# A change to a kernel

A Trainium2 kernel in Tile. Each change is traced through the code before it is run; then its result is given, and at the end why.

## The inputs

From the reference program:

~~~python
D_MODEL = 1024
BATCH = 1
SEQ = 2048
DEPTH = 1
HEAD_DIM = 64
MIX_WIDTH = D_MODEL
FOX_HEADS = (MIX_WIDTH // 2) // HEAD_DIM
SWA_Q_HEADS = (MIX_WIDTH // 2) // HEAD_DIM
SWA_KV_HEADS = 2
SWA_GROUP = SWA_Q_HEADS // SWA_KV_HEADS
WINDOW = 128
Q_BLOCK = 128
ROPE_THETA = 10000.0
RMS_EPS = 1e-6
FOX_W = FOX_HEADS * HEAD_DIM
SWA_W = SWA_Q_HEADS * HEAD_DIM
SWA_KV_W = SWA_KV_HEADS * HEAD_DIM
IN_SIZES = (FOX_W, FOX_W, FOX_W, FOX_HEADS, FOX_W, SWA_W, SWA_KV_W, SWA_KV_W, SWA_W)
IN_WIDTH = FOX_W * 4 + FOX_HEADS + SWA_W * 2 + SWA_KV_W * 2
kernel_name = "hybrid_fox_swa_sink_parallel_heads"
_drawn_inputs = setup_inputs
def setup_inputs(seed: int = 0) -> dict:
    key = jax.random.key(seed)
    ks = jax.random.split(key, 12)
    x = jax.random.normal(ks[0], (BATCH, SEQ, D_MODEL), jnp.float32)
    c = jax.random.normal(ks[1], (BATCH, D_MODEL), jnp.float32)
    positions = jnp.broadcast_to(jnp.arange(SEQ, dtype=jnp.int32)[None, :], (BATCH, SEQ))
    w_ada = jax.random.normal(ks[2], (DEPTH, D_MODEL, 3 * D_MODEL), jnp.float32) * (0.5 * D_MODEL ** -0.5)
    b_ada = jax.random.normal(ks[3], (DEPTH, 3 * D_MODEL), jnp.float32) * 0.02
    g_pre = 1.0 + 0.1 * jax.random.normal(ks[4], (DEPTH, D_MODEL), jnp.float32)
    w_in = jax.random.normal(ks[5], (DEPTH, D_MODEL, IN_WIDTH), jnp.float32) * D_MODEL ** -0.5
    b_fgate = jax.random.uniform(ks[6], (DEPTH, FOX_HEADS), jnp.float32, 1.0, 4.0)
    sinks = jax.random.normal(ks[7], (DEPTH, SWA_Q_HEADS), jnp.float32)
    w_out = jax.random.normal(ks[8], (DEPTH, MIX_WIDTH, D_MODEL), jnp.float32) * MIX_WIDTH ** -0.5
    g_post = 1.0 + 0.1 * jax.random.normal(ks[9], (DEPTH, D_MODEL), jnp.float32)
    return {"x": x, "c": c, "positions": positions, "w_ada": w_ada, "b_ada": b_ada,
            "g_pre": g_pre, "w_in": w_in, "b_fgate": b_fgate, "sinks": sinks,
            "w_out": w_out, "g_post": g_post}
def setup_inputs(seed=0):
    import zlib
    import numpy as np
    out = dict(_drawn_inputs(seed))
    spreads = {}
    factors = {'sinks': 8.0}
    for name, (base, spread) in spreads.items():
        noise = np.random.default_rng([zlib.crc32(name.encode()), seed]).standard_normal(out[name].shape)
        drawn = base * np.exp(spread * noise) if base else spread * noise
        out[name] = __import__('jax').numpy.asarray(drawn.astype(out[name].dtype))
    for name, factor in factors.items():
        out[name] = (out[name] * factor).astype(out[name].dtype)
    return out
~~~

## The kernel

This version passes the check below. Parts that the changes do not touch are left out, as marked.

~~~python
import math
from contextlib import ExitStack
import concourse.bass as bass
import concourse.tile as tile
from concourse import mybir
from concourse.bass_isa import ReduceOp
from concourse.masks import make_identity
from concourse._compat import with_exitstack
F32 = mybir.dt.float32
F16 = mybir.dt.float16
BF16 = mybir.dt.bfloat16
I16 = mybir.dt.int16
# ... lines 13 to 15 left out
AX = mybir.AxisListType
P = 128
S = 2048
D = 1024
KT = D // P
NB = S // P
CH = 512
NCH = S // CH
HALF = 1024
EPS = 1e-6
PS_SCALE = 2.0 ** -25
NEG = -1.0e30
LOWEST = -3.0e38
VB = P + 8
# ... lines 30 to 34 left out
TWO_PI = 2.0 * math.pi
OFF_QA, OFF_KA, OFF_VA, OFF_FA, OFF_ZA = 0, 512, 1024, 1536, 1544
OFF_QB, OFF_KB, OFF_VB, OFF_ZB = 2056, 2568, 2696, 2824
# ... lines 38 to 54 left out
):
    nc = tc.nc
    V, A, G, PE, SP = nc.vector, nc.scalar, nc.gpsimd, nc.tensor, nc.sync
    xs, os_ = x[0], out[0]
    w_ada0, w_in0, w_out0 = w_ada[0], w_in[0], w_out[0]
# ... lines 60 to 63 left out
    ps_bk = bkx.enter_context(tc.tile_pool(name="ps_bk", bufs=1, space=PSUM, reuse_waits="tile"))
    psx = ExitStack()
    ps_x = psx.enter_context(tc.tile_pool(name="ps_x", bufs=3, space=PSUM, reuse_waits="tile"))
    const = ctx.enter_context(tc.tile_pool(name="const", bufs=1))
# ... lines 68 to 73 left out
    def pow2_floor(dst, src, bits_tag):
        t = sm(1, bits_tag)
        V.tensor_scalar(t[:], src, 1.0e-30, None, op0=ALU.max)
        V.tensor_scalar(dst.bitcast(I32), t[:].bitcast(I32), 0x7F800000, None, op0=ALU.bitwise_and)
    def rsqrt_mean(dst, ss, n, eng=None):
        for _ in rsqrt_parts(dst, ss, n, eng=eng):
            pass
    def rsqrt_parts(dst, ss, n, more=None, eng=None):
# ... lines 82 to 112 left out
    hlate = ctx.enter_context(tc.tile_pool(name="hlate", bufs=1))
    hpool = hpx.enter_context(tc.tile_pool(name="hpool", bufs=1))
    wpool = right.enter_context(tc.tile_pool(name="wpool", bufs=2, side="right"))
# ... lines 116 to 118 left out
    def early_pool(name, bufs):
        return early.enter_context(tc.tile_pool(name=name, bufs=bufs, side="right", reuse_waits="tile"))
    xin, hst, vbw = early_pool("xin", 4), early_pool("hst", 3), early_pool("vbw", 1)
# ... lines 122 to 124 left out
    hT = [(hpool if i < 2 else hlate).tile([P, 2, KT, CH], F16, name=f"hT{i}") for i in range(NCH)]
    cosT = swc.tile([P, S], F32, name="cosT")
    sinT = swc.tile([P, S], F32, name="sinT")
# ... lines 128 to 135 stand in the diff
    identb = const.tile([P, P], BF16, name="identb")
    identh = const.tile([P, P], F16, name="identh")
    dmaskT = const.tile([P, P], BF16, name="dmaskT")
    lift = const.tile([P, 1], F32, name="lift")
    mhalf = const.tile([P, 1], F32, name="mhalf")
    pfl = const.tile([P, 1], F32, name="pfl")
    csum = const.tile([P, 8, NB], F32, name="csum")
    dmask = const.tile([P, P], BF16, name="dmask")
    triu = const.tile([P, P], F32, name="triu")
    ones = const.tile([P, P], F32, name="ones")
    sil = const.tile([P, KT], F32, name="sil")
    kf = const.tile([P, 1], F32, name="kf")
    mxs = const.tile([P, 3], F32, name="mxs")
    bfg = const.tile([P, 8], F32, name="bfg")
    snk = const.tile([P, 8], F32, name="snk")
# ... lines 151 to 154 left out
    def kappa(pw, name):
        kap = const.tile([P, 1], F32, name=f"kap_{name}")
        V.tensor_scalar(kap[:], pw[:], pH[:], 0.125, op0=ALU.mult, op1=ALU.mult)
        return kap
    bk = [ps_bk.tile([P, CH], F32, name=f"bk{n}") for n in range(3)]
    held, order_ = set(), [0, 1, 2]
    def bank(hold=False):
        n = next(n for n in order_ if n not in held)
        order_.remove(n)
        order_.append(n)
        if hold:
            held.add(n)
        return n
# ... lines 168 to 172 left out
    def after(n, f):
        late.append([n, f])
    def tick():
        now = [f for n, f in late if n <= 1]
        late[:] = [[n - 1, f] for n, f in late if n > 1]
        for f in now:
            f()
    wq = {}
    kaps_seen = []
    first = ("kb", "vb", "zb0")
    def w_load(key, pieces, eng=None):
        raw = wpool.tile([P, KT, P], F32, tag="wraw", name=f"wr_{key}")
        o = 0
        for col0, n in pieces:
# ... lines 187 to 197 stand in the diff
        md = mx_d[len(kaps_seen) % 3]
        kaps_seen.append(key)
        G.dma_start(md[:], mx[:])
        wq[key].append(md)
    def w_back(key):
        mxr = mxp.tile([P, P], F32, tag="mxr", name="mxr")
        G.dma_start(mxr[:], wq[key].pop().rearrange("p o -> (p o)").partition_broadcast(P))
        wq[key].append(mxr)
    def w_scale(key):
        floor = key[:2] == "qk"
        raw, mxr = wq[key]
        if key in first:
            mx2 = mxr
        else:
            mx2 = sm(1, "w_mx2")
            V.tensor_reduce(mx2[:], mxr[:], axis=AX.X, op=ALU.max)
        pw = sm(1, "w_pw")
        pow2_floor(pw[:], mx2[:], "w_p2")
        if floor:
            V.tensor_tensor(pw[:], pw[:], pfl[:], op=ALU.max)
        sw = sm(1, "w_sw")
        V.reciprocal(sw[:], pw[:])
        V.tensor_scalar(sw[:], sw[:], 2.0 ** 14, None, op0=ALU.mult)
        wq[key] = [raw, pw, sw]
    def w_high(key):
        raw, pw, sw = wq[key]
        width = VB if key == "vb" else P
        pool = vbw if key == "vb" else wpq if key[0] in "qk" else wpool
        if key[:2] == "va":
            j = int(key[2:])
            if j % 2 == 0:
                wv[j // 2] = fx["wv"].tile([P, 2, KT, 2 * P], F16, tag="whl", name=f"wh_va{j}")
            whl = wv[j // 2][:, :, :, (j % 2) * P:(j % 2 + 1) * P]
        else:
            whl = pool.tile([P, 2, KT, width], F16, tag="whl", name=f"wh_{key}")
        A.activation(whl[:, 0], raw[:], AF.Identity, scale=sw[:])
        wq[key].append(whl)
    def w_low(key, part, parts=2):
        raw, pw, sw, whl = wq[key]
        ks = slice(KT * part // parts, KT * (part + 1) // parts)
        V.scalar_tensor_tensor(whl[:, 1, ks], raw[:, ks], sw[:], whl[:, 0, ks], op0=ALU.mult, op1=ALU.subtract)
        if part == parts - 1:
            wq[key] = whl
            pws[key] = pw
# ... lines 242 to 258 left out
    pws = {}
    scl, isc, czs, kaps, nscl, snd = {}, {}, {}, {}, {}, {}
    def col(name):
        return const.tile([P, 1], F32, name=name)
# ... lines 263 to 274 left out
            V.tensor_scalar(scl[key][:], kap[:], kaps["kb"][:], 0.125, op0=ALU.mult, op1=ALU.mult)
# ... lines 276 to 287 left out
            V.tensor_tensor(fac8[:, n:n + 1], kaps["vb" if kind == "zb" else f"va{j}"][:], czs[key][:], op=ALU.mult)
# ... lines 289 to 305 left out
    def value_units(p, ci, vt):
        st_ = {}
        def unit(n_):
# ... lines 309 to 316 left out
            if n_ % 8 == 7:
                t0, heads = 4 * ci + 2 * m, slice(4 * p, 4 * p + 4)
                hi, lo = vt[:, t0:t0 + 2, heads, 0:64], vt[:, t0:t0 + 2, heads, 65:VW]
# ... lines 320 to 338 left out
    xt, rstd, xlate = {}, {}, {}
    def load_x(t):
        if t // 4 == 1:
            xt[t] = hT[3][:, (t % 4) // 2, 4 * (t % 2):4 * (t % 2) + 4, :].rearrange("p k n -> p (k n)").bitcast(F32)
        else:
            xt[t] = (xlate["pool"] if t >= 12 else xin).tile([P, D], F32, tag="xt", name=f"xt{t}")[:]
        SP.dma_start(xt[t], xs[t * P:(t + 1) * P, :])
    def squares(ci, us=range(4), eng=None):
        if ci not in rstd:
            rstd[ci] = sm(4, "ss"), sm(4, "rst")
        for u in us:
            junk = hst.tile([P, D], BF16, tag="junk", name="junk", bufs=1)
            x_, sum_ = xt[ci * 4 + u], rstd[ci][0][:, u:u + 1]
            if eng is None:
                A.activation(junk[:], x_, AF.Square, accum_out=sum_)
            else:
# ... lines 355 to 368 stand in the diff
            PE.transpose(px[:, u * P:(u + 1) * P], xt[ci * 4 + u][:, k * P:(k + 1) * P], ident[:])
        hf = hst.tile([P, CH], F32, tag="hf", name="hf")
        hi, lo = hT[ci][:, 0, k, :], hT[ci][:, 1, k, :]
        def scaled():
            for dst in ([hi] if k % 2 == 0 else []) + [hf[:]]:
# ... lines 374 to 380 stand in the diff
        scaled, split = turn(ci, k)
        after(1, scaled)
        after(2, split)
# ... lines 384 to 395 stand in the diff
            rr = slice(32 * r, 32 * r + 32)
            SP.dma_start(cosT[rr, gc], cs_[gr, :])
            SP.dma_start(sinT[rr, gc], (sp_ if r % 2 else sn_)[gr, :])
    def vb_units(ci):
        st_ = {}
        def unit(n_):
# ... lines 402 to 405 left out
            ps = bk[st_[u // 2]][:, o:o + VB]
# ... lines 407 to 410 left out
            if n_ % 4 == 3:
                t0, n = 4 * ci + 2 * (u // 2), st_[u // 2]
                ps2 = bk[n][:, 0:2 * VB].rearrange("p (t c) -> p t c", t=2)
                def high():
                    for h in range(2):
                        A.activation(vb[:, t0:t0 + 2, h, 0:64], ps2[:, :, 64 * h:64 * h + 64], AF.Copy, scale=PS_SCALE)
                def low():
                    for h in range(2):
                        V.scalar_tensor_tensor(vb[:, t0:t0 + 2, h, 64:128], ps2[:, :, 64 * h:64 * h + 64], PS_SCALE,
                                               vb[:, t0:t0 + 2, h, 0:64], op0=ALU.mult, op1=ALU.subtract)
                    V.scalar_tensor_tensor(fl[:, t0:t0 + 2, :], ps2[:, :, P:VB], kf[:],
                                           bfg[:].unsqueeze(1).broadcast_to([P, 2, 8]), op0=ALU.mult, op1=ALU.add)
                    release(n)
                if ci:
                    after(1, high)
                    after(2, low)
                    return
# ... lines 428 to 441 stand in the diff
                after(1, whole)
                after(2, parts)
        return [lambda n=n: unit(n) for n in range(8)]
    start = ExitStack()
# ... lines 446 to 451 stand in the diff
        posi = st.tile([4, CH], I32, name="posi")
        posf = st.tile([4, CH], F32, name="posf")
        sel = st.tile([4, 4, 32], F32, name="sel")
        V.memset(ones[:], 1.0)
        V.memset(lift[:], LIFT_A)
        V.memset(mhalf[:], -0.5)
        SP.dma_start(rowc[0:KT], c[0].rearrange("(k p) -> k p", p=P))
        SP.dma_start(rowc[KT:KT + 1], inv_freq.rearrange("p o -> o p"))
        SP.dma_start(posi[:], positions[0].rearrange("(g n) -> g n", g=4))
        wa = {}
        def load_ada(half, k):
            wa[half, k] = hT[1 + k // 4][:, (k % 4) // 2, 4 * (k % 2):4 * (k % 2) + 4, :].rearrange(
                "p k n -> p (k n)").bitcast(F32)
# ... lines 465 to 481 stand in the diff
        V.tensor_copy(colc[:], bk[0][:, 0:KT + 1])
        th = st.tile([P, KT], F32, name="th")
        A.activation(th[:], colc[:, 0:8], AF.Tanh, scale=0.5)
        hc = st.tile([P, KT], F32, name="hc")
# ... lines 486 to 494 stand in the diff
            for n in range(2):
# ... lines 496 to 503 stand in the diff
                if first_:
                    V.tensor_scalar(acc[half][:, cc], wa[half, k][:, cc], sil[:, k:k + 1], None, op0=ALU.mult)
                else:
                    V.scalar_tensor_tensor(acc[half][:, cc], wa[half, k][:, cc], sil[:, k:k + 1], acc[half][:, cc],
                                           op0=ALU.mult, op1=ALU.add)
        def ada_sum(half, end):
            ada_mm(half, ones[:], acc[half], False, end)
        def ada_col(half, dst, top):
            for h in range(2):
                V.tensor_reduce(top[:, h:h + 1], pm[half][h][:], axis=AX.X, op=ALU.max, apply_absolute_value=True)
                for k in range(4 * h, 4 * h + 4):
                    V.scalar_tensor_tensor(acc[half][:, k * P:(k + 1) * P], pm[half][h][:, (k % 4) * P:(k % 4 + 1) * P],
                                           1.0, ident[:], op0=ALU.mult, op1=ALU.mult, accum_out=dst[:, k:k + 1])
# ... lines 517 to 538 stand in the diff
            e = math.floor(math.log2(rest))
            q = 2.0 ** (e - 11)
            part = math.floor(rest / q) * q
            parts.append(part)
            rest -= part
        PI_IN = 3.1415925
# ... lines 545 to 697 stand in the diff
            PE.matmul(pb[0][:, 0:1], wq["kb"][:, 1, k, :], sh2[:, k, 0:1], start=False, stop=False)
# ... lines 699 to 724 stand in the diff
    psx = ExitStack()
# ... lines 726 to 743 left out
    def const_turn():
        px = bk[bank()][:]
        PE.matmul(px[0:XR, 0:P], fx["cst"][:], identh[:], start=True, stop=True)
        after(1, lambda: A.activation(fx["crow"][64:XR, :], px[64:XR, 0:P], AF.Copy))
    def va_units(p, ci):
        us = [lambda n=n: va_group(p, ci)[n]() for n in range(16)]
# ... lines 750 to 752 left out
        if (p, ci) not in va_made:
# ... lines 754 to 756 left out
    def swa_pool(name, bufs, **kw):
        return swa.enter_context(tc.tile_pool(name=name, bufs=bufs, reuse_waits="tile", **kw))
# ... lines 759 to 765 left out
    xlate["pool"] = xlx.enter_context(tc.tile_pool(name="xlate", bufs=4, reuse_waits="tile"))
    fl = fap.tile([P, NB, 8], F32, name="fl")
    kst = [kvp.tile([P, 2, S], F16, name=f"kst{g}") for g in range(2)]
    vb = kvp.tile([P, NB, 2, P], F16, name="vb")
    def evac_rope(ci, finish, pool, own=False):
        cols_ = slice(ci * CH, (ci + 1) * CH)
        def evac(ps, free):
            qf = swt.tile([P, CH], F32, tag="qf", name="qf")
            qs = swt.tile([P, CH], F32, tag="qs", name="qs")
            qc = op_.tile([P, CH], F32, tag="tz", name="qc")
# ... lines 776 to 782 stand in the diff
                    SP.dma_start(qs[32 * r:32 * r + 32, :], qf[32 * (r ^ 1):32 * (r ^ 1) + 32, :])
            def cos():
                if own:
                    V.tensor_tensor(qc[:], qf[:], cosT[:, cols_], op=ALU.mult)
                else:
                    V.scalar_tensor_tensor(qc[:], ps, PS_SCALE, cosT[:, cols_], op0=ALU.mult, op1=ALU.mult)
# ... lines 789 to 801 left out
    def kb_units(ci):
        cols_ = slice(ci * CH, (ci + 1) * CH)
        def finish(stg):
            for g in range(2):
                for h in range(2):
                    SP.dma_start(kst[g][64 * h:64 * h + 64, :, cols_], stg[64 * g:64 * g + 64, :, :])
        if ci == 0:
            return evac_rope(0, finish, stp, True)
        return proj_units("kb", ci, evac_rope(ci, finish, stp))
# ... lines 811 to 854 left out
    class Pair:
# ... lines 856 to 884 left out
            self.sm_ = sws.tile([P, 4, P + 1], F32, tag="ss", name="sm_")
# ... lines 886 to 888 left out
        def turn(self):
# ... lines 890 to 894 left out
                        stp.tile([P, 2, CH], F16, tag="st", name="ptb") for b in range(2)]
# ... lines 896 to 898 left out
            def split():
# ... lines 900 to 903 left out
                for n in range(2):
                    G.affine_select(ptt[0][:, n], fold[:, n], [[0, 4], [-1, P]], ALU.is_ge, 0.0,
                                    base=-1, channel_multiplier=1)
                    G.affine_select(ptt[1][:, n], fold[:, n], [[0, 4], [1, P]], ALU.is_ge, 0.0,
                                    base=0, channel_multiplier=-1)
# ... lines 909 to 925 left out
    pkeys, punits = [], []
    def add(key, us):
        if key in ("va01", "va23"):
            for j in key[2:]:
                add(f"va{j}", [])
        elif key not in pkeys and key not in ("kb", "vb"):
            at = len(punits) - {"za3": 4}.get(key, 20 if key[:2] == "za" else 0)
            for n, (lead, f) in enumerate(((42, lambda: w_load(key, pieces(key))), (31, lambda: w_max(key)),
                                           (21, lambda: w_back(key)), (12, lambda: w_scale(key)),
                                           (9, lambda: w_high(key)), (7, lambda: w_low(key, 0)),
                                           (5, lambda: w_low(key, 1)), (4, lambda: w_done(key)))):
                if n >= 4 and key[:2] in ("qk", "za"):
                    lead -= 1
                if n < 4 and key == "qb0":
                    lead += (16, 14, 12, 4)[n]
                if key[:2] in ("zb", "va"):
                    lead += {"va0": 26, "va2": 26, "zb3": 18}.get(key, 8)
# ... lines 943 to 949 stand in the diff
                else:
                    events.setdefault(max(at - lead, n), []).append(f)
        if key not in pkeys:
            pkeys.append(key)
        punits.extend(us)
    events = {}
    others = []
    for kind, j in (("zb", 0), ("zb", 1), ("zb", 2), ("va", 0), ("zb", 3), ("va", 1)):
        key = f"{kind}{j}"
        if kind == "va":
            others += [(("va01", "va23")[j], us) for ci in range(4 - 2 * j) for us in va_units(j, ci)]
        else:
            others += [(key, proj_units(key, ci, evac_z(4 + j, key, ci))) for ci in range(NCH)]
# ... lines 963 to 1014 stand in the diff
    qbs = [(f"qb{c_ // 4}", qb_units(c_ // 4, c_ % 4)) for c_ in range(2, 16)]
    n_o = 7
    for n, (key, us) in enumerate(qbs):
        add(key, us)
        lim = 7 + 6 * (n + 1) // 5 if n + 1 < len(qbs) else len(others)
        for key2, us2 in others[n_o:lim]:
# ... lines 1021 to 1024 left out
    for us in va_units(1, 2):
        add("va23", us)
    def evac_qk(hd, ci):
        cols_ = slice(ci * CH, (ci + 1) * CH)
        def evac(ps, free):
            T = Ts[hd % 2]
            stg = stp.tile([P, 2, CH], F16, tag="st", name="stq")
            def lo():
# ... lines 1033 to 1044 left out
        j, ci = hd // 2, 2 * (hd % 2) + n
        return proj_units(f"za{j}", ci, evac_z(j, f"za{j}", ci))
    for ci in range(NCH):
        add("qk0", qk_units(0, ci))
    N_QK0 = len(punits)
    for us in va_units(1, 3):
# ... lines 1051 to 1071 left out
        for _ in range(n):
# ... lines 1073 to 1095 left out
        base = N_PRO
# ... lines 1097 to 1186 left out
        for slot, r0, r1 in ((0, 64, 66), (2, 66, 68), (0, 68, 69)):
# ... lines 1188 to 1190 left out
        px = bk[bank()][:]
# ... lines 1192 to 1247 left out
        us = [lambda u=u, pc=pc: seg(u, pc) for u in range(4) for pc in range(ci + 1)]
# ... lines 1249 to 1261 left out
            self.st = ps_st.tile([P, 2 * CH], F32, tag="st", name="sta")
# ... lines 1263 to 1274 left out
        def high(self):
            self.ph = fxh.tile([P, 2, 2 * CH], F16, tag="ph", name="pha")
            A.activation(self.ph[:, 0, :self.w], self.p32[:, :self.w], AF.Copy)
# ... lines 1278 to 1301 left out
        for ci in range(NCH):
# ... lines 1303 to 1307 left out
        for ci in range(NCH):
# ... lines 1309 to 1332 left out
            w_raw[m] = stp.tile([P, CH], F32, tag="st", name=f"wo{m}")
# ... lines 1334 to 1340 left out
        raw, hi = w_raw.pop(m), w_slot(k)[:, cc]
# ... lines 1342 to 1347 left out
        def tile(self, shape, dtype, **kw):
            v = self.flat[:, self.n * HALF:(self.n + 1) * HALF]
            self.n = (self.n + 1) % 4
            if dtype == F32:
                return v.bitcast(F32)
            if dtype == BF16:
                v = v.bitcast(BF16)
            return v.rearrange("p (a b) -> p a b", a=shape[1])
# ... lines 1356 to 1396 left out
                junk = stp.tile([P, KT, P], BF16, tag="st", name="zj")
# ... lines 1398 to 1428 left out
                junk = stp.tile([P, 2, CH], BF16, tag="st", name="yj")
# ... lines 1430 to 1461 left out
                junk = stp.tile([P, 2, CH], BF16, tag="st", name="yj")
# ... lines 1463 to 1469 left out
        def root(self):
            ss = self.ss
            more = sm(4, "a_ri")[:, 0:1]
            G.tensor_scalar(more, ss[:, 0:1], ss[:, 1:2], D * EPS, op0=ALU.add, op1=ALU.add)
            self.rst = sm(1, "y_rs")
            G.tensor_tensor(self.rst[:], more, mhalf[:], op=ALU.pow)
# ... lines 1476 to 1499 left out
        for _ in range(n):
# ... lines 1501 to 1532 left out
        for _ in range(3):
# ... lines 1534 to 1617 left out
        for _ in range(4):
# ... lines 1619 to 1648 left out
~~~

## The check

Each version is built for the chip and then run in the instruction-level simulator with its race detector on. The run must end, and the outputs must be finite and agree with the reference within bounds. A version can fail by a data race, a semaphore race, a deadlock, NaN or inf, wrong values, a read of memory that it has not written, or a refusal by the build. The simulator fills memory that was never written with NaN and refuses most reads of bytes that still belong to an earlier tile. Tile gives a tile its slot at its first write; tiles of one tag take their slots in the order in which the code first writes them, while other ready work may be reordered; a deadlock over slots is found when the kernel is built. The race detector takes semaphore waits and drains, with what follows from them, as order. Queue order serves between TensorE's matmuls and transposes, except in the row-tile case below; on another engine it does not order a compute instruction's write after an earlier compute instruction's read, whatever the distance. It also counts as data races, when nothing orders them, two engines on one PSUM bank and 32-partition quadrant, reads included; two matmuls from different row tiles of one tiling mode into one bank and quadrant; and two Pool instructions in which different Q7 cores both read or both write the same 16 partitions, the cores being counted from each operand's start partition. A wait on an engine's compute instruction covers its earlier compute instructions. Most reads of SBUF or PSUM bytes last written under another tensor's name are refused, padding included.

## Change 1, to the kernel above

~~~diff
--- before.py
+++ after.py
@@ -128,8 +128,8 @@
     pH = const.tile([P, 1], F32, name="pH")
     Gp = const.tile([P, KT], F32, name="Gp")
     Shp = const.tile([P, KT], F32, name="Shp")
-    Gx = const.tile([P, KT], F32, name="Gx")
-    s0 = {key: const.tile([P, 1], F32, name=f"s0_{key}") for key in ("kb", "vb")}
+    s0 = const.tile([P, 1], F32, name="s0")
+    r0 = const.tile([P, 1], F32, name="r0")
     bkb = const.tile([P, 1], F32, name="bkb")
     bvb = trig.tile([P, VB], F32, name="bvb")
     ident = const.tile([P, P], F32, name="ident")
@@ -187,11 +187,6 @@
             (eng or G).dma_start(raw[:, :, o:o + n], w_in0[:, col0:col0 + n].rearrange("(k p) n -> p k n", p=P))
             o += n
         wq[key] = [raw]
-    def w_load_kv():
-        raw = vbw.tile([P, KT, P + VB], F32, tag="wraw", name="wr_kv")
-        for o, col0, n in ((0, OFF_KB, 2 * P), (2 * P, OFF_FA, 8)):
-            G.dma_start(raw[:, :, o:o + n], w_in0[:, col0:col0 + n].rearrange("(k p) n -> p k n", p=P))
-        wq["kb"], wq["vb"], wq["kv"] = [raw[:, :, 0:P]], [raw[:, :, P:]], raw
     def w_max(key):
         mx = sm(1, "w_mx")
         V.tensor_reduce(mx[:], wq[key][0][:], axis=AX.XY, op=ALU.max, apply_absolute_value=True)
@@ -355,14 +350,16 @@
                 eng.scalar_tensor_tensor(junk[:], x_, 1.0, x_, op0=ALU.mult, op1=ALU.mult, accum_out=sum_)
     def root(ci):
         ss, rst = rstd[ci]
-        f = 1.0 if ci else 2.0 ** -18
         rv = sm(4, "rs_v")
-        G.tensor_scalar(rv[:], ss[:], f / D, f * EPS, op0=ALU.mult, op1=ALU.add)
+        G.tensor_scalar(rv[:], ss[:], 1.0 / D, EPS, op0=ALU.mult, op1=ALU.add)
         G.tensor_tensor(rst[:], rv[:], mhalf[:].broadcast_to([P, 4]), op=ALU.pow)
-    def normal(ci, us=range(4)):
+    def normal(ci, us=range(4), eng=None):
         for u in us:
             t, r = ci * 4 + u, rstd[ci][1][:, u:u + 1]
-            V.tensor_scalar(xt[t], xt[t], r, None, op0=ALU.mult)
+            if eng is A:
+                A.activation(xt[t], xt[t], AF.Copy, scale=r)
+            else:
+                (eng or V).tensor_scalar(xt[t], xt[t], r, None, op0=ALU.mult)
     def turn(ci, k, px=None):
         px = px or ps_x.tile([P, CH], F32, tag="x", name="px")
         for u in range(4):
@@ -374,7 +371,7 @@
                 A.activation(dst, px[:], AF.Identity, scale=Gp[:, k:k + 1], bias=Shp[:, k:k + 1])
         def split():
             if k % 2:
-                V.tensor_copy(hi, hf[:])
+                (G if ci == 1 else V).tensor_copy(hi, hf[:])
             V.tensor_tensor(lo, hf[:], hi, op=ALU.subtract)
         return scaled, split
     def turn_x(ci, k):
@@ -384,12 +381,10 @@
     def remake(k):
         hg = hst.tile([P, CH], F32, tag="hf", name="hg")
         hi, lo = hT[0][:, 0, k, :], hT[0][:, 1, k, :]
-        A.activation(hg[:], lo, AF.Identity, scale=Gx[:, k:k + 1], bias=Shp[:, k:k + 1])
-        def high():
-            V.scalar_tensor_tensor(hg[:], hi, Gx[:, k:k + 1], hg[:], op0=ALU.mult, op1=ALU.add)
-            A.activation(hi, hg[:], AF.Copy)
-        after(1, high)
-        after(2, lambda: V.tensor_tensor(lo, hg[:], hi, op=ALU.subtract))
+        A.activation(hg[:], lo, AF.Identity, scale=r0[:], bias=Shp[:, k:k + 1])
+        after(1, lambda: V.scalar_tensor_tensor(hg[:], hi, r0[:], hg[:], op0=ALU.mult, op1=ALU.add))
+        after(2, lambda: A.activation(hi, hg[:], AF.Copy))
+        after(3, lambda: G.tensor_tensor(lo, hg[:], hi, op=ALU.subtract))
     def spread(g):
         gr, gc = slice(32 * g, 32 * g + 32), slice(g * CH, (g + 1) * CH)
         for r in range(4):
@@ -428,14 +423,14 @@
                 own = {}
                 def whole():
                     own[0] = hst.tile([P, 2, VB], F32, tag="hf", name="vt0")
-                    V.scalar_tensor_tensor(own[0][:], ps2, s0["vb"][:], bvb[:].unsqueeze(1).broadcast_to([P, 2, VB]),
+                    V.scalar_tensor_tensor(own[0][:], ps2, s0[:], bvb[:].unsqueeze(1).broadcast_to([P, 2, VB]),
                                            op0=ALU.mult, op1=ALU.add)
                     release(n)
                 def parts():
                     f = own[0]
                     for h in range(2):
                         A.activation(vb[:, t0:t0 + 2, h, 0:64], f[:, :, 64 * h:64 * h + 64], AF.Copy)
-                        V.tensor_tensor(vb[:, t0:t0 + 2, h, 64:128], f[:, :, 64 * h:64 * h + 64],
+                        G.tensor_tensor(vb[:, t0:t0 + 2, h, 64:128], f[:, :, 64 * h:64 * h + 64],
                                         vb[:, t0:t0 + 2, h, 0:64], op=ALU.subtract)
                     V.scalar_tensor_tensor(fl[:, t0:t0 + 2, :], f[:, :, P:VB], kaps["vb"][:],
                                            bfg[:].unsqueeze(1).broadcast_to([P, 2, 8]), op0=ALU.mult, op1=ALU.add)
@@ -446,6 +441,7 @@
     st = start.enter_context(tc.tile_pool(name="start", bufs=1, reuse_waits="tile"))
     pmx = ExitStack()
     ps_m = pmx.enter_context(tc.tile_pool(name="ps_m", bufs=2, space=PSUM, reuse_waits="tile"))
+    first_kb = []
     with tc.manual_schedule():
         rows = st.tile([32, P], F32, name="rows")
         rowc = st.tile([KT + 1, P], F32, name="rowc")
@@ -465,17 +461,24 @@
             SP.dma_start(wa[half, k], w_ada0[k * P:(k + 1) * P, half * D:(half + 1) * D])
         A.dma_start(rows[0:8], g_pre[0].rearrange("(k p) -> k p", p=P))
         A.dma_start(rows[8:32], b_ada[0].rearrange("(k p) -> k p", p=P))
+        raw_kv = vbw.tile([P, KT, P + VB], F32, tag="wraw", name="wr_kv")
+        wq["kb"], wq["vb"] = [raw_kv[:, :, 0:P]], [raw_kv[:, :, P:]]
+        def load_kv(eng, o, col0, n):
+            eng.dma_start(raw_kv[:, :, o:o + n], w_in0[:, col0:col0 + n].rearrange("(k p) n -> p k n", p=P))
         for k in range(KT):
             load_ada(1, k)
+        make_identity(nc, ident)
+        load_kv(G, 0, OFF_KB, P)
         for t in range(4):
             load_x(t)
-        make_identity(nc, ident)
-        w_load_kv()
-        G.dma_start(snk[:], sinks[0].partition_broadcast(P))
-        G.dma_start(bfg[:], b_fgate[0].partition_broadcast(P))
+        load_kv(SP, P, OFF_VB, P)
+        load_kv(SP, 2 * P, OFF_FA, 8)
+        SP.dma_start(bfg[:], b_fgate[0].partition_broadcast(P))
+        SP.dma_start(snk[:], sinks[0].partition_broadcast(P))
         V.tensor_copy(identb[:], ident[:])
         V.tensor_copy(identh[:], ident[:])
         PE.transpose(bk[0][:, 0:KT + 1], rowc[:], ident[0:KT + 1, 0:KT + 1])
+        PE.transpose(bk[2][:, 0:4 * KT], rows[:], ident[0:32, 0:32])
         colc = st.tile([P, KT + 1], F32, name="colc")
         cols = st.tile([P, 32], F32, name="cols")
         V.tensor_copy(sel[:], ident[0:4, 0:4].unsqueeze(2).broadcast_to([4, 4, 32]))
@@ -486,9 +489,9 @@
         V.tensor_scalar(hc[:], colc[:, 0:8], 0.5, None, op0=ALU.mult)
         V.tensor_copy(posf[:], posi[:])
         V.scalar_tensor_tensor(sil[:], th[:], 1.0, hc[:], op0=ALU.add, op1=ALU.mult)
-        PE.matmul(bk[1][:], sel[:].rearrange("g a b -> g (a b)"), posf[:], start=True, stop=True)
         silb = st.tile([P, KT, P], F32, name="silb")
         V.tensor_copy(silb[:], sil[:].unsqueeze(2).broadcast_to([P, KT, P]))
+        PE.matmul(bk[1][:], sel[:].rearrange("g a b -> g (a b)"), posf[:], start=True, stop=True)
         pm = {1: [ps_m.tile([P, CH], F32, tag="m", name="pm") for _ in range(2)]}
         acc = [wpool.tile([P, D], F32, tag="wraw", name="acc0"), st.tile([P, D], F32, name="acc1")]
         def ada_mm(half, lhsT, rows_, begin, end):
@@ -496,8 +499,6 @@
                 PE.matmul(pm[half][n][:], lhsT, rows_[:, n * CH:(n + 1) * CH], start=begin, stop=end)
         def ada_pe(half, k, begin=False, end=False):
             ada_mm(half, silb[:, k, :], wa[half, k], begin, end)
-        ada_pe(1, 0, True)
-        PE.transpose(bk[2][:, 0:4 * KT], rows[:], ident[0:32, 0:32])
         def ada_dve(half, k, first_, parts=1):
             for n in range(parts):
                 cc = slice(n * D // parts, (n + 1) * D // parts)
@@ -517,22 +518,12 @@
             V.tensor_tensor(top[:, 0:1], top[:, 0:1], top[:, 1:2], op=ALU.max)
         def col8(name):
             return st.tile([P, KT], F32, name=name)
-        zero = st.tile([P, P], F32, name="zero")
-        V.memset(zero[:], 0.0)
-        dm32 = st.tile([P, P], F32, name="dm32")
-        G.affine_select(dm32[:], zero[:], [[-1, P]], ALU.is_ge, NEG, base=0, channel_multiplier=1)
-        dm32t = st.tile([P, P], F32, name="dm32t")
-        G.affine_select(dm32t[:], zero[:], [[1, P]], ALU.is_ge, NEG, base=0, channel_multiplier=-1)
-        G.affine_select(triu[:], ones[:], [[1, P]], ALU.is_ge, 0.0, base=0, channel_multiplier=-1)
-        A.activation(dmask[:], dm32[:], AF.Copy)
-        A.activation(dmaskT[:], dm32t[:], AF.Copy)
-        V.tensor_copy(cols[:], bk[2][:, 0:4 * KT])
-        mx5 = st.tile([P, 5], F32, name="mx5")
-        for n, o in ((0, 0), (1, 8), (2, 16)):
-            V.tensor_reduce(mx5[:, n:n + 1], cols[:, o:o + 8], axis=AX.X, op=ALU.max, apply_absolute_value=True)
+        def col1(name):
+            return st.tile([P, 1], F32, name=name)
         ang = st.tile([P, CH], F32, name="ang")
         kh = st.tile([P, CH], F32, name="kh")
         kl = st.tile([P, CH], F32, name="kl")
+        tm = st.tile([P, CH], F32, name="tm")
         MAGIC = 1.5 * 2.0 ** 23
         rest, parts = TWO_PI, []
         for _ in range(3):
@@ -545,153 +536,160 @@
         sp_ = trig.tile([P, CH], F32, name="sp_")
         sn_ = trig.tile([P, CH], F32, name="sn_")
         cs_ = trig.tile([P, CH], F32, name="cs_")
-        def angle_a():
-            V.tensor_scalar(ang[:], bk[1][:], colc[:, KT:KT + 1], None, op0=ALU.mult)
-            V.tensor_scalar(kl[:], ang[:], 1.0 / TWO_PI, MAGIC, op0=ALU.mult, op1=ALU.add)
-            V.tensor_scalar(kl[:], kl[:], -MAGIC, None, op0=ALU.add)
-            V.tensor_scalar(kh[:], kl[:], MAGIC * 2048.0, None, op0=ALU.add)
-            V.tensor_scalar(kh[:], kh[:], -MAGIC * 2048.0, None, op0=ALU.add)
-            V.tensor_tensor(kl[:], kl[:], kh[:], op=ALU.subtract)
-        def angle_b(n):
+        zero = st.tile([P, P], F32, name="zero")
+        V.memset(zero[:], 0.0)
+        V.tensor_copy(cols[:], bk[2][:, 0:4 * KT])
+        mx4 = st.tile([P, 4], F32, name="mx4")
+        for n, o in ((0, 0), (1, 8), (2, 16)):
+            V.tensor_reduce(mx4[:, n:n + 1], cols[:, o:o + 8], axis=AX.X, op=ALU.max, apply_absolute_value=True)
+        V.tensor_scalar(ang[:], bk[1][:], colc[:, KT:KT + 1], None, op0=ALU.mult)
+        V.tensor_scalar(kl[:], ang[:], 1.0 / TWO_PI, MAGIC, op0=ALU.mult, op1=ALU.add)
+        V.tensor_scalar(kl[:], kl[:], -MAGIC, None, op0=ALU.add)
+        V.tensor_scalar(kh[:], kl[:], MAGIC * 2048.0, None, op0=ALU.add)
+        V.tensor_scalar(kh[:], kh[:], -MAGIC * 2048.0, None, op0=ALU.add)
+        V.tensor_tensor(kl[:], kl[:], kh[:], op=ALU.subtract)
+        dm32 = st.tile([P, P], F32, name="dm32")
+        G.affine_select(dm32[:], zero[:], [[-1, P]], ALU.is_ge, NEG, base=0, channel_multiplier=1)
+        dm32t = st.tile([P, P], F32, name="dm32t")
+        G.affine_select(dm32t[:], zero[:], [[1, P]], ALU.is_ge, NEG, base=0, channel_multiplier=-1)
+        G.affine_select(triu[:], ones[:], [[1, P]], ALU.is_ge, 0.0, base=0, channel_multiplier=-1)
+        A.activation(dmask[:], dm32[:], AF.Copy)
+        A.activation(dmaskT[:], dm32t[:], AF.Copy)
+        def turns_of(n):
             for kk in (kh, kl):
-                V.scalar_tensor_tensor(ang[:], kk[:], -parts[n], ang[:], op0=ALU.mult, op1=ALU.add)
-        def angle_c():
+                G.tensor_scalar(tm[:], kk[:], -parts[n], None, op0=ALU.mult)
+                G.tensor_tensor(ang[:], ang[:], tm[:], op=ALU.add)
+        def angle_end():
             V.tensor_scalar(ang[:], ang[:], PI_IN, -PI_IN, op0=ALU.min, op1=ALU.max)
-            A.activation(sp_[:], ang[:], AF.Sin)
             V.scalar_tensor_tensor(kh[:], ang[:], -1.0, ang[:], op0=ALU.mult, op1=ALU.max)
             V.tensor_scalar(kh[:], kh[:], -1.0, math.pi / 2, op0=ALU.mult, op1=ALU.add)
+        def sines():
+            A.activation(sp_[:], ang[:], AF.Sin)
             A.activation(cs_[:], kh[:], AF.Sin)
             A.activation(sn_[:], sp_[:], AF.Copy, scale=-1.0)
-        for k in (1, 3, 5, 7):
-            ada_pe(1, k)
-        angle_a()
+        for n in range(3):
+            turns_of(n)
+        for k in (0, 1):
+            ada_pe(1, k, k == 0)
+        V.tensor_reduce(mx4[:, 3:4], wq["kb"][0], axis=AX.XY, op=ALU.max, apply_absolute_value=True)
+        PE.transpose(bk[0][0:4, 0:P], mx4[:], ident[:])
         ada_dve(1, 2, True)
-        angle_b(0)
-        angle_b(1)
+        m4 = st.tile([4, 1], F32, name="m4")
+        V.tensor_reduce(m4[:], bk[0][0:4, 0:P], axis=AX.X, op=ALU.max)
+        dg4 = st.tile([4, 4], F32, name="dg4")
+        V.tensor_scalar(dg4[:], ident[0:4, 0:4], m4[:], None, op0=ALU.mult)
+        ada_pe(1, 3)
+        PE.matmul(bk[0][:, P:P + 4], ones[0:4, :], dg4[:], start=True, stop=True)
         ada_dve(1, 4, False)
-        angle_b(2)
-        angle_c()
-        for n, key in enumerate(first[:2]):
-            V.tensor_reduce(mx5[:, 3 + n:4 + n], wq[key][0], axis=AX.XY, op=ALU.max, apply_absolute_value=True)
+        mr = st.tile([P, 4], F32, name="mr")
+        V.tensor_copy(mr[:], bk[0][:, P:P + 4])
+        wq["kb"].append(mr[:, 3:4])
+        w_scale("kb")
+        w_high("kb")
+        squares(0)
+        ada_pe(1, 5)
         ada_dve(1, 6, False)
+        ada_dve(1, 7, False, 2)
         ada_sum(1, True)
-        PE.transpose(bk[0][0:5, 0:P], mx5[:], ident[:])
         for k in range(KT):
             load_ada(0, k)
         for t in range(4, 8):
             load_x(t)
         w_load("zb0", pieces("zb0"), SP)
-        squares(0)
-        m5 = st.tile([5, 1], F32, name="m5")
-        V.tensor_reduce(m5[:], bk[0][0:5, 0:P], axis=AX.X, op=ALU.max)
-        dg5 = st.tile([5, 5], F32, name="dg5")
-        V.tensor_scalar(dg5[:], ident[0:5, 0:5], m5[:], None, op0=ALU.mult)
-        PE.matmul(bk[0][:, P:P + 5], ones[0:5, :], dg5[:], start=True, stop=True)
         top1 = st.tile([P, 2], F32, name="top1")
         scl0 = col8("scl0")
         ada_col(1, scl0, top1)
-        mr = st.tile([P, 5], F32, name="mr")
-        V.tensor_copy(mr[:], bk[0][:, P:P + 5])
+        gm, pG, ipG = col1("gm"), col1("pG"), col1("ipG")
+        V.tensor_scalar(gm[:], top1[:, 0:1], mr[:, 2:3], 1.0, op0=ALU.add, op1=ALU.add)
         scl1 = col8("scl1")
         V.tensor_tensor(scl1[:], scl0[:], cols[:, 16:24], op=ALU.add)
+        V.tensor_scalar(gm[:], gm[:], mr[:, 0:1], 32.0, op0=ALU.mult, op1=ALU.mult)
         gcol = col8("gcol")
         V.scalar_tensor_tensor(gcol[:], scl1[:], 1.0, cols[:, 0:8], op0=ALU.add, op1=ALU.mult)
-        gm = st.tile([P, 1], F32, name="gm")
-        V.tensor_scalar(gm[:], top1[:, 0:1], mr[:, 2:3], 1.0, op0=ALU.add, op1=ALU.add)
-        V.tensor_tensor(gm[:], gm[:], mr[:, 0:1], op=ALU.mult)
-        bw = st.tile([P, 1], F32, name="bw")
-        V.tensor_tensor(bw[:], mr[:, 3:4], mr[:, 4:5], op=ALU.max)
-        V.tensor_tensor(bw[:], bw[:], gm[:], op=ALU.mult)
-        px_ = st.tile([P, 1], F32, name="px_")
-        pow2_floor(px_[:], bw[:], "p2t")
-        sx = st.tile([P, 1], F32, name="sx")
-        V.reciprocal(sx[:], px_[:])
-        Gs = col8("Gs")
-        V.tensor_scalar(Gs[:], gcol[:], sx[:], 2.0 ** 14, op0=ALU.mult, op1=ALU.mult)
-        w2 = st.tile([P, 2, KT, P + VB], F16, name="wh_x")
-        raw_kv = wq["kv"]
-        W2 = P + VB
-        def w2_high(k, o, n):
-            A.activation(w2[:, 0, k, o:o + n], raw_kv[:, k, o:o + n], AF.Identity, scale=Gs[:, k:k + 1])
-        def w2_low(k, o, n):
-            V.scalar_tensor_tensor(w2[:, 1, k, o:o + n], raw_kv[:, k, o:o + n], Gs[:, k:k + 1], w2[:, 0, k, o:o + n],
-                                   op0=ALU.mult, op1=ALU.subtract)
-        ss, rst = rstd[0]
+        pow2_floor(pG[:], gm[:], "p2t")
+        V.reciprocal(ipG[:], pG[:])
+        G0 = col8("G0")
+        V.tensor_scalar(G0[:], gcol[:], ipG[:], 2.0 ** 14, op0=ALU.mult, op1=ALU.mult)
         root(0)
-        for k in range(KT):
-            w2_high(k, 0, P)
-            w2_low(k, 0, P)
-            if k % 2:
-                u = k // 2
-                if u == 3:
-                    A.activation(xt[u], xt[u], AF.Copy, scale=rst[:, u:u + 1])
-                else:
-                    V.tensor_scalar(xt[u], xt[u], rst[:, u:u + 1], None, op0=ALU.mult)
+        normal(0, (0, 1))
+        for u, eng in ((2, A), (3, G)):
+            normal(0, (u,), eng)
+        w_low("kb", 0, 1)
         pm[0] = [ps_m.tile([P, CH], F32, tag="m", name="pm") for _ in range(2)]
         def turn_plain(k):
             px = ps_x.tile([P, CH], F32, tag="x", name="px")
+            hi, lo = hT[0][:, 0, k, :], hT[0][:, 1, k, :]
             for u in range(4):
                 PE.transpose(px[:, u * P:(u + 1) * P], xt[u][:, k * P:(k + 1) * P], ident[:])
-            A.activation(hT[0][:, 0, k, :], px[:], AF.Copy)
-            V.tensor_tensor(hT[0][:, 1, k, :], px[:], hT[0][:, 0, k, :], op=ALU.subtract)
-        wq["kb"], wq["vb"], w_raws = w2[:, :, :, 0:P], w2[:, :, :, P:], (wq["kb"], wq["vb"])
-        first_kb = []
+            A.activation(hi, px[:], AF.Copy, scale=G0[:, k:k + 1])
+            if k % 2:
+                hf = hst.tile([P, CH], F32, tag="hf", name="hf")
+                A.activation(hf[:], px[:], AF.Copy, scale=G0[:, k:k + 1])
+                G.tensor_tensor(lo, hf[:], hi, op=ALU.subtract)
+            else:
+                V.scalar_tensor_tensor(lo, px[:], G0[:, k:k + 1], hi, op0=ALU.mult, op1=ALU.subtract)
         ku, vu = proj_units("kb", 0, lambda ps, free: first_kb.append((ps, free))), vb_units(0)
+        for k in range(3):
+            turn_plain(k)
         ada_pe(0, 0, True)
-        turn_plain(0)
-        turn_plain(1)
+        V.tensor_reduce(mxs[:, 1:2], wq["vb"][0], axis=AX.XY, op=ALU.max, apply_absolute_value=True)
+        dgv = st.tile([P, P], F32, name="dgv")
+        V.tensor_scalar(dgv[:], ident[:], mxs[:, 1:2], None, op0=ALU.mult)
+        ku[0]()
+        turn_plain(3)
+        ku[1]()
+        PE.matmul(bk[2][:, 0:P], ones[:], dgv[:], start=True, stop=True)
+        ada_dve(0, 2, True)
+        turn_plain(4)
+        ku[2]()
+        V.tensor_reduce(mxs[:, 1:2], bk[2][:, 0:P], axis=AX.X, op=ALU.max)
+        wq["vb"].append(mxs[:, 1:2])
+        w_scale("vb")
+        ada_dve(0, 3, False)
         ada_pe(0, 1)
-        for k in range(2, KT):
-            turn_plain(k)
-            ku[k - 2]()
-            if k == 4:
-                ada_pe(0, 2)
-                ada_dve(0, 3, True)
-            if k == 6:
-                ada_dve(0, 4, False)
-        for k in range(KT):
-            w2_high(k, P, VB)
-            w2_low(k, P, VB)
-            if k == 1:
-                ada_dve(0, 5, False)
-            if k == 5:
-                ada_dve(0, 6, False)
+        turn_plain(5)
+        ku[3]()
+        turn_plain(6)
+        ada_dve(0, 4, False)
+        ku[4]()
+        turn_plain(7)
+        w_high("vb")
+        angle_end()
+        ku[5]()
+        sines()
+        w_low("vb", 0, 1)
+        ada_dve(0, 5, False)
+        ada_dve(0, 6, False)
+        ada_dve(0, 7, False, 2)
         ku[6]()
         ku[7]()
-        ada_dve(0, KT - 1, False, 2)
         for n, u in enumerate(vu):
-            if n == 4:
+            if n == 1:
                 ada_sum(0, True)
             u()
-        wq["kb"], wq["vb"] = w_raws
-        for n, key in enumerate(first[:2]):
-            wq[key].append(mr[:, 3 + n:4 + n])
+        for t in range(8, 12):
+            load_x(t)
+        squares(1)
         top0 = st.tile([P, 2], F32, name="top0")
         shf0 = col8("shf0")
         ada_col(0, shf0, top0)
+        bm, ipH, r0 = col1("bm"), col1("ipH"), const.tile([P, 1], F32, name="r0")
+        V.tensor_scalar(bm[:], top0[:, 0:1], mr[:, 1:2], gm[:], op0=ALU.add, op1=ALU.add)
         shf = col8("shf")
         V.tensor_tensor(shf[:], shf0[:], cols[:, 8:16], op=ALU.add)
-        V.tensor_tensor(top0[:, 0:1], top0[:, 0:1], mr[:, 1:2], op=ALU.add)
-        bm = st.tile([P, 1], F32, name="bm")
-        V.scalar_tensor_tensor(bm[:], gm[:], 32.0, top0[:, 0:1], op0=ALU.mult, op1=ALU.add)
         pow2_floor(pH[:], bm[:], "p2t")
-        ipH = st.tile([P, 1], F32, name="ipH")
         V.reciprocal(ipH[:], pH[:])
         V.tensor_scalar(Shp[:], shf[:], ipH[:], 2.0 ** 14, op0=ALU.mult, op1=ALU.mult)
-        V.tensor_scalar(Gp[:], gcol[:], ipH[:], 2.0 ** 14, op0=ALU.mult, op1=ALU.mult)
-        V.tensor_scalar(Gx[:], Gp[:], 2.0 ** -9, None, op0=ALU.mult)
         sh2 = st.tile([P, KT, 2], F16, name="sh2")
         V.tensor_copy(sh2[:, :, 0], Shp[:])
         V.tensor_tensor(sh2[:, :, 1], Shp[:], sh2[:, :, 0], op=ALU.subtract)
         shb = st.tile([P, 2, KT, P], F16, name="shb")
-        for b in range(2):
-            G.tensor_copy(shb[:, b], sh2[:, :, b].unsqueeze(2).broadcast_to([P, KT, P]))
-        w_scale("kb")
-        w_high("kb")
-        w_low("kb", 0, 1)
-        w_scale("vb")
-        w_high("vb")
-        w_low("vb", 0, 1)
+        A.activation(shb[:, 0], sh2[:, :, 0].unsqueeze(2).broadcast_to([P, KT, P]), AF.Copy)
+        G.tensor_copy(shb[:, 1], sh2[:, :, 1].unsqueeze(2).broadcast_to([P, KT, P]))
+        V.tensor_scalar(Gp[:], gcol[:], ipH[:], 2.0 ** 14, op0=ALU.mult, op1=ALU.mult)
+        V.tensor_tensor(r0[:], pG[:], ipH[:], op=ALU.mult)
+        V.tensor_scalar(s0[:], r0[:], PS_SCALE, None, op0=ALU.mult)
+        root(1)
         pb = [ps_m.tile([P, CH], F32, tag="m", name="pb") for _ in range(2)]
         PE.matmul(pb[0][:, 0:2], wq["kb"][:, 0, 0, :], sh2[:, 0, :], start=True, stop=False)
         for k in range(KT):
@@ -699,26 +697,23 @@
         for k in range(1, KT):
             PE.matmul(pb[0][:, 0:2], wq["kb"][:, 0, k, :], sh2[:, k, :], start=False, stop=(k == KT - 1))
         for k in range(KT):
-            for n, (a, b) in enumerate(((0, 0), (1, 0), (0, 1))):
+            for n, (a, b) in enumerate(((0, 0), (0, 1), (1, 0))):
                 PE.matmul(pb[1][:, 0:VB], shb[:, a, k, :], wq["vb"][:, b, k, :],
                           start=(k == 0 and n == 0), stop=(k == KT - 1 and n == 2))
-        for key in ("kb", "vb"):
-            kaps[key] = kappa(pws[key], key)
-            V.reciprocal(s0[key][:], kaps[key][:])
-            V.tensor_scalar(s0[key][:], s0[key][:], px_[:], 2.0 ** -23, op0=ALU.mult, op1=ALU.mult)
-        V.tensor_scalar(kf[:], kaps["vb"][:], PS_SCALE, None, op0=ALU.mult)
+        normal(1, (0, 1))
+        for u, eng in ((2, A), (3, G)):
+            normal(1, (u,), eng)
         b2 = st.tile([P, 2], F32, name="b2")
         V.tensor_copy(b2[:], pb[0][:, 0:2])
         V.tensor_scalar(bkb[:], b2[:, 0:1], b2[:, 1:2], PS_SCALE, op0=ALU.add, op1=ALU.mult)
         V.tensor_scalar(bvb[:], pb[1][:, 0:VB], PS_SCALE, None, op0=ALU.mult)
+        for key in ("kb", "vb"):
+            kaps[key] = kappa(pws[key], key)
+        V.tensor_scalar(kf[:], kaps["vb"][:], PS_SCALE, None, op0=ALU.mult)
         V.tensor_scalar(pfl[:], ipH[:], 0.5, None, op0=ALU.mult)
-        squares(1)
-        root(1)
         V.tensor_reduce(mxs[:, 2:3], wq["zb0"][0][:], axis=AX.XY, op=ALU.max, apply_absolute_value=True)
         V.tensor_scalar(csum[:].rearrange("p h t -> p (h t)"), ident[:], mxs[:, 2:3], None, op0=ALU.mult)
         spread(0)
-        for t in range(8, 12):
-            load_x(t)
     pmx.close()
     start.close()
     psx.close()
@@ -776,7 +771,7 @@
             stg = (pool or abp).tile([P, 2, CH], F16, tag="st", name="stb")
             def copy():
                 if own:
-                    A.activation(qf[:], ps, AF.Identity, scale=s0["kb"][:], bias=bkb[:])
+                    A.activation(qf[:], ps, AF.Identity, scale=s0[:], bias=bkb[:])
                 else:
                     A.activation(qf[:], ps, AF.Copy, scale=PS_SCALE)
                 for r in range(4):
@@ -943,7 +938,7 @@
                 if n == 0 and key in ("qk1", "za0"):
                     lead += 8
                 if key == "zb1":
-                    lead = at - (6, 38, 46, 67, 71, 73, 75, 77)[n]
+                    lead = at - (0, 6, 14, 35, 39, 41, 43, 45)[n]
                 if key == "zb0":
                     if n >= 3:
                         events.setdefault(at - (9, 9, 8, 7, 6)[n - 3], []).append(f)
@@ -963,52 +958,53 @@
     def at_slice(n, f):
         events.setdefault(n, []).append(f)
     def z_all():
-        PE.matmul(bk[2][:, 0:P], ones[:], csum[:].rearrange("p h t -> p (h t)"), start=True, stop=True)
-        V.tensor_reduce(mxs[:, 2:3], bk[2][:, 0:P], axis=AX.X, op=ALU.max)
+        pz = bk[bank()][:, 0:P]
+        PE.matmul(pz, ones[:], csum[:].rearrange("p h t -> p (h t)"), start=True, stop=True)
+        V.tensor_reduce(mxs[:, 2:3], pz, axis=AX.X, op=ALU.max)
         wq["zb0"].append(mxs[:, 2:3])
-    at_slice(10, z_all)
-    for u in range(4):
-        at_slice(u, lambda u=u: normal(1, (u,)))
+    at_slice(4, z_all)
     at_slice(1, lambda: [load_x(t) for t in range(12, 16)])
-    at_slice(0, lambda: kb_units(0)(*first_kb[0]))
-    for ci in range(NCH):
+    def first_out():
+        kb_units(0)(*first_kb[0])
+        tick()
+    at_slice(0, first_out)
+    def turn_now(k):
+        for f in turn(1, k):
+            f()
+    for ci in range(1, NCH):
         n0 = len(punits)
-        if ci == 0:
-            punits += [lambda: None for _ in range(16)]
-        else:
-            add("kb", kb_units(ci))
-            add("vb", vb_units(ci))
+        add("kb", kb_units(ci))
+        add("vb", vb_units(ci))
+        add(*others[ci])
+        if ci == 2:
+            add(*others[5])
+            add(*others[6])
+        mine, punits[n0:] = punits[n0:], []
+        at_ = ([16, 17, 18, 19, 20, 21, 22, 23], [16, 18, 20, 22, 24, 26, 28, 30], [])[ci - 1]
+        if ci == 1:
+            punits += [lambda k=k: turn_now(k) for k in range(3)]
+        for n, u in enumerate(mine):
+            punits.append(u)
+            if ci == 1 and n < 5:
+                punits.append(lambda n=n: turn_now(n + 3))
+            if n in at_:
+                punits.append(lambda ci=ci, k=at_.index(n): turn_x(ci + 1, k))
         if ci < 3:
-            if ci:
-                add(*others[ci])
-            if ci == 2:
-                add(*others[0])
-                add(*others[4])
-                add(*others[5])
-            mine, punits[n0:] = punits[n0:], []
-            at_ = ([6, 7, 8, 9, 10, 11, 12, 13], [12, 14, 16, 18, 20, 21, 22, 23], [16, 18, 20, 22, 24, 26, 28, 30])[ci]
-            for n, u in enumerate(mine):
-                punits.append(u)
-                if n in at_:
-                    punits.append(lambda ci=ci, k=at_.index(n): turn_x(ci + 1, k))
-            if ci == 1:
-                for u in range(4):
-                    at_slice(n0 + 4 + u, lambda u=u: squares(2, (u,)))
-                    at_slice(n0 + 9 + u, lambda u=u: normal(2, (u,)))
-                    at_slice(n0 + 16 + 2 * u, lambda u=u: squares(3, (u,)))
-                    at_slice(len(punits) + 2 + 2 * u, lambda u=u: normal(3, (u,)))
-                at_slice(n0 + 8, lambda: root(2))
-                at_slice(len(punits) - 7, lambda: root(3))
-                for k in range(KT):
-                    at_slice(n0 + 20 + 3 * k, lambda k=k: remake(k))
-            at_slice((12, 22, 30)[ci], lambda ci=ci: spread(ci + 1))
+            for u in range(4):
+                at_slice(n0 + (10 if ci == 1 else 0) + 2 * u, lambda ci=ci, u=u: squares(ci + 1, (u,)))
+                at_slice(n0 + (19 + u if ci == 1 else 9 + 2 * u), lambda ci=ci, u=u: normal(ci + 1, (u,)))
+            at_slice(n0 + (18 if ci == 1 else 8), lambda ci=ci: root(ci + 1))
+        if ci == 2:
+            for k in range(KT):
+                at_slice(n0 + 34 + 7 * k // 2, lambda k=k: remake(k))
+        at_slice(n0 + 2, lambda ci=ci: spread(ci))
     n0 = len(punits)
     at_slice(n0, lambda: open_fox())
     at_slice(n0 + 8, gates)
     add("qb0", qb_units(0, 0))
-    add(*others[3])
+    add(*others[0])
     add("qb0", qb_units(0, 1))
-    add(*others[6])
+    add(*others[4])
     N_PRO = len(punits)
     for n in range(4):
         at_slice(N_PRO + 20 + 3 * n, lambda: next(fx["sums"], None))
~~~

### Trace

1. The hunks, in order.
- Constants: `Gx` and the `s0` dict go. Module tiles `s0` and `r0` arrive.
- `w_load_kv` is removed. `raw_kv` is loaded inline by G (kb) and SP (vb, fa).
- `root` loses the factor 2^-18. `normal` gains an engine argument.
- `split`: G copies `hi` for ci == 1.
- `remake` scales by `r0`, uses three delays, and G forms `lo`.
- `whole`/`parts`: `s0[:]`, and a G subtract.
- `first_kb` moves up. The loads and the `bk[2]` transpose are reordered.
- The angle reduction moves to G through `tm`. `mx4` replaces `mx5`.
- `G0 = gcol/pG·2^14` is applied in `turn_plain`. The weights use plain `w_high`/`w_low`.
- The vb maximum goes through `dgv` and `bk[2]`.
- A second `r0` is allocated and written, `s0 = r0·PS_SCALE`, `load_x(8..11)` moves earlier, and `shb[:, 0]` moves to A.
- `evac_rope` uses `s0`. The zb1 leads change, `z_all` takes `bank()`, and the chunk loop is rewritten.

2. Is `r0` written under the name that `remake` reads? There are two allocations: `r0 = const.tile([P, 1], F32, name="r0")` at the top, and `bm, ipH, r0 = col1("bm"), col1("ipH"), const.tile([P, 1], F32, name="r0")` inside `with tc.manual_schedule():`. A `with` block opens no Python scope, so the second line rebinds the kernel's local. The closure `remake` is called from `at_slice` events later and sees the second tile. `V.tensor_tensor(r0[:], pG[:], ipH[:], ...)` writes that tile. The first tile is never written, so it takes no slot, since slots are given at first write. The second tile gets the single slot of its tag in the `bufs=1` pool. Whether the builder objects to an unused tile of the same name is not printed.

3. Is `s0` written before it is read? `whole` reads `s0[:]` and `bvb`, and it is queued by `after(1, whole)` during `vu`. The write `V.tensor_scalar(s0[:], r0[:], PS_SCALE, ...)` comes later in the block. No `tick()` is printed in the start block, so `whole` runs at the first tick after it, following the writes of `s0`, `bvb` and `kaps["vb"]`. `copy` in `evac_rope` is reached from `first_out` at slice 0, also after them.

4. Do the scales agree?
- `root` now gives plain rstd, so `hT[0] = xn·gcol·2^14/pG`.
- `gm = (top1 + max|b_scale| + 1)·max|g_pre|·32` and |xn| ≤ 32, with pG > gm/2. So |hT[0]| < 2^15, which is finite in F16.
- `bm = top0 + mr[1] + gm` equals the old value, in which `gm` lacked the 32.
- In `remake`, `hg = lo·r0 + Shp + hi·r0` with `r0 = pG/pH` gives `xn·Gp + Shp`, the same form as `turn`.
- In `whole`, `ps·r0·PS_SCALE + bvb` has the units of `ps·PS_SCALE` for later chunks. `parts` multiplies by `kaps["vb"]`, matching `kf = kaps·PS_SCALE`.
- The product order ((0,0),(0,1),(1,0)) sums the same three terms, with `start` on the first.

5. Bank `bk[0]`: are there conflicts? The `colc` copy reads it. The transpose of `mx4` then writes `[0:4, 0:P]`, and V reduces that into `m4`. The matmul with `start=True` writes columns 128–131, and `mr` copies them. No accumulation group is open there. The Trainium skill, PSUM — Partial Sum Buffer, states that a first matmul clears written-bits and leaves data in place. All accessors are V and PE on one tile, which Tile orders by bank.

6. Does the hard-coded `PE.matmul(bk[2][:, 0:P], ones[:], dgv[:], start=True, ...)` break an open group?
- `order_` starts as [0, 1, 2], and no `bank()` call is printed before `ku[0]`, so the kb group takes n = 0.
- `vu` runs after the reduce of `bk[2]` and takes 1 and 2, releasing them only in `whole`.
- `cols` was copied out of `bk[2]` earlier, and `ang` out of `bk[1]`.
- `proj_units` is left out. On the printed order, kb accumulates in `bk[0]`, away from this matmul.

7. Can `bank()` run out? After the start block, banks 0, 1 and 2 are all held. `first_out` queues the kb evacuation and calls `tick()`, which runs both `whole` closures and releases 1 and 2.
- Slices 0–2 are `turn_now(0..2)`, which use `ps_x`.
- `punits[3]` is kb unit 0 of chunk 1 and takes a bank.
- `z_all` at slice 4 takes a free bank without holding it. It writes and reduces at once, and a bank freed by `whole` remains available.
- kb unit n sits at index 3 + 2n, after `turn_now(n + 2)`. The k it needs is ready if unit n covers k = n, as `ku[0]` after `turn_plain(0..2)` implies.

8. Is `hT[3]` overwritten while it holds x tiles 4–7? `normal(1)` ends in the start block, and `turn_now(0..7)` ends at slice 12. `turn_x(3, k)` falls in the ci = 2 section. `wa` lives in `hT[1]` and `hT[2]`, and its last readers (`ada_dve(0, 7)`) precede `turn_now(0)`. `load_x(8..11)` needs the four `xin` slots, whose readers `turn_plain(0..7)` are issued earlier.

9. Are chunks 2 and 3 ordered?
- ci = 1, n0 = 0: `mine` has 24 units. `squares(2)` runs at 10–16, `root` at 18 and `normal` at 19–22. Unit n = 16 lands at 3 + 16 + 5 = 24, so `turn_x(2, 0)` is at 25. The section has 24 + 3 + 5 + 8 = 40 entries.
- ci = 2, n0 = 40: squares at 40–46, root at 48, normal at 49–55, first `turn_x(3, 0)` at 57. The last `turn_x(2, 7)` at 39 has `split` two ticks later, well before kb unit 7.
- `spread(ci)` at n0 + 2 precedes each rope evacuation.

10. Is `hT[0]` remade before its readers?
- `remake(k)` runs at 74 + 7k//2, from 74 to 98, plus three ticks.
- Section 2 has 40 + 8 = 48 entries and ends at 88. Section 3 has 24 entries and ends at 112.
- `others[0]` (zb0, chunk 0) and `others[4]` (zb1, chunk 0) moved behind `qb_units(0, 0)` at 112 or later. `others[5]` and `[6]` are zb1 chunks 1 and 2. Indices 0–6 are each added once, and `n_o = 7`.
- `hf` has three slots. `hg` is released within three ticks, and remakes are 3–4 slices apart.

11. Do the zb1 weights fit the `wraw` slots? `w_load` fires at slice 0 and `w_done` at 45. The first zb1 unit comes after n = 24 of section 2, at slice 68 or later. Slots: `acc0` is first written at `ada_dve(0, 2, True)`, the zb0 raw tile is written before it, and `acc0` is freed after `ada_col(0)`. zb1 then takes that slot. zb0's `w_scale` is at `at − 9` with at = 16, which is slice 7, after `z_all` at 4. The `whl` tag in `vbw` has one slot for vb. kb uses `wpq`, since `key[0]` is "k".

12. Are the new G and A operands legal?
- Every new G operand is SBUF: `kh`, `kl`, `tm`, `ang`, `hf`, `hg`, `hi`, `lo`, `xt`, `rst`, `vb`, `f`. All start at partition 0 over 128 partitions, so each Q7 core keeps its own 16.
- The Trainium skill, GPSIMD Engine Reference, says the engine has no PSUM access. Odd k in `turn_plain` therefore goes through `hf`, while even k reads `px` on V.
- `AF.Copy` with a pointer scale has SBUF output.
- `wq["vb"][0]` stays a list until `w_low`.
- Space shrinks with `w2` gone.

13. Weighing. No printed line yields a certain fault. The riskiest new access is the `dgv` matmul into `bk[2]` during the kb accumulation, and it is closed by `order_ = [0, 1, 2]` giving kb bank 0. The remaining risks lie in unprinted code: the duplicate `r0` allocation and bank release timing. The forecast is a pass.

Verdict before the run: it passes the check (chance of passing: 62 in 100).

### Result

The version passed the check. It also gave the right result on a Trainium2 chip.

## Why change 1 passed

A near version read memory that it had not written, or went out of bounds:

~~~text
RuntimeError: Attempt to read data for sbuf tensor cosT_111 (id: 10) accessed memory that's uninitialized
~~~

From that version to this one:

~~~diff
--- before.py
+++ after.py
@@ -998,5 +998,5 @@
             for k in range(KT):
                 at_slice(n0 + 34 + 7 * k // 2, lambda k=k: remake(k))
-        at_slice(n0 + (2, 10, 10)[ci - 1], lambda ci=ci: spread(ci))
+        at_slice(n0 + 2, lambda ci=ci: spread(ci))
     n0 = len(punits)
     at_slice(n0, lambda: open_fox())
~~~

The exposed place is the rotary table. For chunks 1 to 3, only `spread(ci)` writes `cosT[rr, gc]`, and `cos` in `evac_rope` reads `cosT[:, cols_]` when the chunk's kb projection is evacuated. The rewritten loop moved both.

With eight units per projection (`ku[0]` to `ku[7]`), `n0` is 0, 40 and 88, and kb unit 7 sits at slices 15, 47 and 95. `at_slice(n0 + 2, ...)` issues the DMAs at 2, 42 and 90, ahead of each of these. The kernel above was protected by issuing them at slices 12, 22 and 30.

The near version's `(2, 10, 10)` gives 2, 50 and 98, three slices after unit 7 for chunks 2 and 3. The message names `cosT_111` but not the reader or the columns. The reader is likely `cos` for chunk 2, traced before slice 50; its exact delay stands in left-out lines.

The rule comes from the code and the message: a read is ordered only behind writes traced before it, so a read traced first meets unwritten bytes. The passing version was also right on the chip; the near version on a chip is not run.

The trace in hindsight. Step 9 decided it: "`spread(ci)` at n0 + 2 precedes each rope evacuation" is true, though uncounted (2, 42, 90 against 15, 47, 95). Step 13 ranked the `dgv` matmul as riskiest and did not list this place.

Step 7 is false in "kb unit n sits at index 3 + 2n": that holds for n ≤ 5, and units 6 and 7 sit at 14 and 15. Step 11 places the first zb1 unit "after n = 24"; it is n = 24 itself, at slice 68. Step 12 is wrong that `wq["vb"][0]` stays a list: `wq["vb"]` is the list until `w_low`, and its element 0 is the slice `raw_kv[:, :, P:]`.

Steps 3, 6, 7 and 9 to 11 rested on left-out lines (`proj_units`, the tick loop). The pass settles the doubts about the duplicate `r0` allocation, bank release timing and the matmul into `bk[2]`.

To carry over. When a slice schedule is rewritten, compute for each chunk the slice of a deferred table write such as `spread(ci)` and the slice of the unit that triggers its first read. Count inserted units per chunk, because an offset that is safe for one chunk can fall after the reader in another.
